# A change to a kernel

A Trainium2 kernel in raw Bass. Each change is traced through the code before it is run; then its result is given, and at the end why.

## The inputs

From the reference program:

~~~python
D_MODEL = 2048
BATCH = 1
SEQ = 256
DEPTH = 1
DEC_BATCH = 8
DEC_SEQ = 1
PAST_LEN = 2048
PAGE_SIZE = 128
MIX_WIDTH = D_MODEL
GLA_WIDTH = MIX_WIDTH // 2
RWKV_WIDTH = MIX_WIDTH - GLA_WIDTH
GLA_HEADS = 4
GLA_DV = GLA_WIDTH // GLA_HEADS
GLA_DK = GLA_DV // 2
GLA_KEY_WIDTH = GLA_HEADS * GLA_DK
GLA_GATE_RANK = 16
GLA_GATE_NORMALIZER = 16.0
GLA_CHUNK = 64
RWKV_HEAD = 64
RWKV_HEADS = RWKV_WIDTH // RWKV_HEAD
RWKV_W_RANK = 64
RWKV_A_RANK = 64
RWKV_G_RANK = 128
GLA_SPLITS = (GLA_KEY_WIDTH, GLA_KEY_WIDTH, GLA_WIDTH, GLA_GATE_RANK, GLA_WIDTH)
RWKV_SPLITS = (RWKV_WIDTH, RWKV_W_RANK, RWKV_WIDTH, RWKV_WIDTH, RWKV_A_RANK, RWKV_G_RANK)
GLA_COLS = sum(GLA_SPLITS)
RWKV_COLS = sum(RWKV_SPLITS)
IN_COLS = GLA_COLS + RWKV_COLS
N_GROUPS = 4
EXPERTS_PER_GROUP = 8
TOP_K_IN_GROUP = 2
EXPERT_FF = 512
NORM_EPS = 1e-6
GLA_NORM_EPS = 1e-5
RWKV_GN_EPS = 64e-5
kernel_name = 'hymba_gla_rwkv7_hmoe_adaln'
~~~

The reference program's inputs, by name, type and shape:

~~~text
x_prompt: float32 [1, 256, 2048]
x_sample: float32 [8, 1, 2048]
state_gla: float32 [1, 8, 4, 128, 256]
state_rwkv: float32 [1, 8, 16, 64, 64]
state_shift: float32 [1, 8, 3328]
c_prompt: float32 [1, 2048]
c_sample: float32 [8, 2048]
w_ada: float32 [1, 2048, 12288]
b_ada: float32 [1, 12288]
norm_mix: float32 [1, 2048]
norm_ffn: float32 [1, 2048]
w_in: float32 [1, 2048, 6416]
gla_gate_w2: float32 [1, 16, 512]
gla_gate_b: float32 [1, 512]
gla_norm: float32 [1, 256]
rwkv_mu: float32 [1, 3328]
rwkv_w0: float32 [1, 1024]
rwkv_w2: float32 [1, 64, 1024]
rwkv_a0: float32 [1, 1024]
rwkv_a2: float32 [1, 64, 1024]
rwkv_g2: float32 [1, 128, 1024]
rwkv_k_k: float32 [1, 1024]
rwkv_k_a: float32 [1, 1024]
rwkv_r_k: float32 [1, 16, 64]
rwkv_gn_w: float32 [1, 1024]
rwkv_gn_b: float32 [1, 1024]
w_out: float32 [1, 2048, 2048]
w_router_group: float32 [1, 2048, 4]
w_router_expert: float32 [1, 2048, 32]
w_exp_gate: float32 [1, 4, 8, 2048, 512]
w_exp_up: float32 [1, 4, 8, 2048, 512]
w_exp_down: float32 [1, 4, 8, 512, 2048]
norm_final: float32 [2048]
w_ada_final: float32 [2048, 4096]
b_ada_final: float32 [4096]
~~~

## The kernel

This version passes the check below. Parts that the changes do not touch are left out, as marked.

~~~python
from contextlib import ExitStack
import numpy as np
import concourse.bass as bass
from concourse import mybir
F32 = mybir.dt.float32
F32R = mybir.dt.float32r
I32 = mybir.dt.int32
ALU = mybir.AluOpType
ACT = mybir.ActivationFunctionType
AX = mybir.AxisListType
P = 128
D = 2048
KD = D // P
NP_ = 256
NS = 8
NT = NP_ + NS
TC = NP_ // P
COND = 1 + NS
CPAD = 32
BANK = 512
GLA_H, GLA_DK, GLA_DV = 4, 128, 256
GATE_RANK = 16
RH, RD = 16, 64
NPAIR = RH // 2
CH = 64
NCH = NP_ // CH
RCOLS = 3328
GCOLS = 3088
NG, NE, FF = 4, 8, 512
NEXP = NG * NE
SLOT = 64
CAP = SLOT - NS
PASSES = -(-NP_ // CAP)
RING = 4096
MIX_SLOTS, MOE_SLOTS = 4, 6
STEPS = 6
NPAIRS = NEXP // 2
EPS, GLA_EPS, GN_EPS = 1e-6, 1e-5, 64e-5
HALF_E = float(np.exp(-0.5))
TQ, TK, TV, TOG, TR, TK7, TV7, TWA, TG7, TGL, NTILE = 0, 4, 8, 16, 24, 32, 40, 48, 49, 50, 51
SHIFT_PARTS = [(0, 0, 0, 1024), (8, 0, 1088, 1024), (16, 0, 2112, 1024), (24, 0, 1024, 64), (24, 64, 3136, 64),
               (25, 0, 3200, 128)]
V_ADA, V_NMIX, V_NFFN, V_NFIN, V_MU, V_GB, V_GN = 0, 128, 144, 160, 176, 202, 206
V_W0, V_A0, V_KK, V_KA, V_RK, V_GW, V_GBI, V_END = 208, 216, 224, 232, 240, 248, 256, 264
M_SH1, M_SC1, M_GT1, M_SH2, M_SC2, M_GT2, M_SHF, M_SCF = range(8)
def hymba_layer(nc, x_prompt, x_sample, state_gla, state_rwkv, state_shift, c_prompt, c_sample,
# ... lines 47 to 52 left out
    with ctx:
        sems = {}
        def S(name):
            if name not in sems:
                sems[name] = ctx.enter_context(nc.semaphore(name))
            return sems[name]
        ONCE = {
            "pe_step": (
                "cT_ps vec_ps shs_ps gl_ps vs_ps ks_ps gz_ps kd_ps gst_ps gs_o os_ps gn_ps kn_ps sv_ps "
                "sr_ps ys_ps lg_ps lgt_ps hsx_ps rk_ps "),
            "act_step": (
                "c_silu h_hi0 h_hi1 gl_hi vs_evac ks_evac g_ln eg kd_e kd_evac gst_evac_a gst_evac gates_act or_evac "
                "gos_evac gla_sq gla_root kk_sq kn_root rate sv_w sv_evac bonus_in sr_evac o_hi0 gn_sq gn_root o_hi1 o_hi2 lg_evac rt_e1 "
                "rt_e2 "),
            "dve_step": (
                "c_zeroed cT_ready vecs_ready shs_ready h_lo0 h_lo1 gl_lo gl_ready g_z g_log kd gla_ms "
                "gla_done kk_raw kn_inv cw kk_done rb_done sv_rest ck_zero y_all "
                "gn_c gn_ms rt_d1 rt_d2 routed cap_ready "),
        }
        def once(name):
            for sem, steps in ONCE.items():
                if name in steps.split():
                    return S(sem), steps.split().index(name) + 1
            raise KeyError(name)
        def sb(name, cols, rows=P, dt=F32):
            return ctx.enter_context(nc.sbuf_tensor(name, [rows, cols], dt))
        sizes = (("ring", (MOE_SLOTS - 1) * RING + KD * NT), ("ht", KD * NT), ("g2", 1024), ("pj", NTILE * NT))
        with ExitStack() as parts:
            ring_r, ht_r, g2_r, pj_r = (parts.enter_context(nc.sbuf_tensor(f"{name}_parts", [P, cols], F32R))
                                  for name, cols in sizes)
        ring, ht_flat, g2, pj_flat = (sb(name, cols) for name, cols in sizes)
        ta = ring[:, MIX_SLOTS * RING:MOE_SLOTS * RING]
        tb = ring[:, 2 * RING:MIX_SLOTS * RING]
        xt = sb("xt", KD * NT)[:].rearrange("p (k n) -> p k n", n=NT)
        ht = ht_flat[:].rearrange("p (k n) -> p k n", n=NT)
        pj = pj_flat[:].rearrange("p (k n) -> p k n", n=NT)
        mod = sb("mod", 8 * KD * COND)[:].rearrange("p (s k n) -> p s k n", s=8, n=COND)
        vecs = sb("vecs", V_END)
        ident = sb("ident", P)
        ones = sb("ones", P)
# ... lines 93 to 105 left out
        gscale = sb("gscale", KD * COND)[:].rearrange("p (k n) -> p k n", n=COND)
        shs = misc[:, 0:26 * NS].rearrange("p (t n) -> p t n", n=NS)
        pb = [ctx.enter_context(nc.psum_tensor(f"pb{i}", [P, BANK], F32)) for i in range(8)]
        x_tok = ta[:, 0:TC * D].rearrange("p (c d) -> p c d", d=D)
        x_row = ta[0:NS, TC * D:TC * D + D]
        c_row = ta[0:COND, TC * D + D:TC * D + 2 * D]
        w_hi = ring_r[:, MIX_SLOTS * RING:(MIX_SLOTS + 1) * RING].rearrange("p (m k c) -> p m k c", m=2, c=P)
        ht_hi = ring_r[:, (MOE_SLOTS - 1) * RING:].rearrange("p (k n) -> p k n", n=NT)
        ht_lo = ht_r[:].rearrange("p (k n) -> p k n", n=NT)
        gl_w = g2[:, 512:768].rearrange("p (k c) -> p k c", c=GATE_RANK)
        gl_lo, gl_hi = (g2_r[:, at:at + 256].rearrange("p (k c) -> p k c", c=GATE_RANK) for at in (512, 768))
# ... lines 117 to 139 left out
        eg = rstd[:, 0:GLA_H * NS]
# ... lines 141 to 146 left out
        def tiles8(flat):
            return flat.rearrange("p (t n) -> p t n", n=NT)
# ... lines 149 to 159 left out
        bp, kp, vp, ltm, mtm, lo, tm, tt, pm, um = bufs
# ... lines 161 to 167 left out
        SI = 8
# ... lines 169 to 172 left out
        def room(cols):
            at[0] += cols
            return pj_flat[:, at[0] - cols:at[0]]
# ... lines 176 to 202 left out
        def slot(s):
            return ring[:, s * RING:(s + 1) * RING]
        def weight_tile(mem, s, m):
            return mem[:, s * RING:(s + 1) * RING].rearrange("p (k c) -> p k c", c=256)[:, :, m * P:(m + 1) * P]
        def ada_src(sec):
            return (w_ada[0, :, sec * D:(sec + 1) * D] if sec < 6 else
                    w_ada_final[:, (sec - 6) * D:(sec - 5) * D]).rearrange("(k p) c -> p k c", p=P)
        IN_ROUND = 4
        IN_TILES = 50
        block = ctx.enter_context(nc.Block())
        class Chain:
            def __init__(self, eng, name):
                self.eng, self.sem, self.n = eng, S(name), 0
            def __call__(self, ins):
                self.n += 1
                ins.then_inc(self.sem, 1)
                self.eng.wait_ge(self.sem, self.n)
        def levels(flat, size):
            v = flat.rearrange("p (b n) -> p b n", n=size)
            return v, v[:, :, size // 2 - 1:size // 2].to_broadcast([P, GLA_H * NP_ // size, size])
        GATHER_BANKS = (7, 0, 1, 7)
        def own(x):
            return x.rearrange("p k (q s) -> p k q s", q=2)[:, :, :, NS:SLOT]
        G_BANKS = ((0, 1, 2, 6), (3, 4, 5, 6))
        LEVELS = 8
        @block.sync
        def _(sp):
            def ada_load(sec):
                src = ada_src(sec)
                for i in range(8):
                    rnd, s = 2 * sec + i // 4, i % 4
                    if rnd > 0:
                        sp.wait_ge(S("ring_free"), MIX_SLOTS * (rnd - 1) + s + 1)
                    sp.dma_start(slot(s).rearrange("p (k c) -> p k c", c=D), src[:, 2 * i:2 * i + 2, :])\
                        .then_inc(S(f"ring_full{s}"), 16)
# ... lines 238 to 257 left out
            def ada_load2(weights, sec, at, peeled=0):
                for i in range(8):
                    s = 1 - i % 2
                    if i < peeled:
                        sp.wait_ge(S("ring_free"), (IN_ROUND + 5) * 4 + 2 if s else (IN_ROUND + 6) * 4 + 1)
                    else:
                        sp.wait_ge(S("r2_free"), (sec - 2) * 8 + (i - 1))
                    src = weights[:, bass.ds(at * D, D)].rearrange("(k p) c -> p k c", p=P)
                    sp.dma_start(slot(s).rearrange("p (k c) -> p k c", c=D), src[:, 2 * i:2 * i + 2, :])\
                        .then_inc(S(f"r2_full{s}"), 16)
# ... lines 268 to 326 left out
        def _(pool):
# ... lines 328 to 341 left out
                link(pool.memset(head_at[r, 14 + h:15 + h], 1.0))
                link(pool.affine_select(out=mincl[r, :], in_=ones[r, 0:CH], compare_op=ALU.is_ge, fill=0.0, base=0,
                                        pattern=[[1, CH]], channel_multiplier=-1))
            assert link.n == N_CONSTS
            for tile, part, col, width in SHIFT_PARTS:
                at = tile * P + part
                pool.dma_start(shift_row[:, at:at + width], state_shift[0, :, col:col + width])\
                    .then_inc(S("shift_in"), 16)
            pool.dma_start(gl_w, w_in[0, :, D:D + GATE_RANK].rearrange("(k p) c -> p k c", p=P)).then_inc(S("shift_in"), 16)
            pool.wait_ge(S("ring_free"), (IN_ROUND + 6) * 4)
            pool.wait_ge(S("in_evac_a"), 25)
            pool.wait_ge(S("in_evac_d"), 25)
            pool.wait_ge(*once("shs_ready"))
            pool.wait_ge(S("so_ps"), 7)
            mix = Chain(pool, "mix_chain")
            rp = pj[:, TR:TG7 + 1, :]
            mix(pool.tensor_tensor(dl[:, :, NP_:NT], shs, rp[:, :, NP_:NT], ALU.subtract))
            pool.tensor_scalar(dl[:, :, 0:1], rp[:, :, 0:1], -1.0, None, ALU.mult)
            mix(pool.tensor_tensor(dl[:, :, 1:NP_], rp[:, :, 0:NP_ - 1], rp[:, :, 1:NP_], ALU.subtract))
# ... lines 361 to 365 left out
            for tile, part, col, width in SHIFT_PARTS:
                at = tile * P + part
                pool.dma_start(ss_prompt[0, :, col:col + width], shift_out[0:1, at:at + width]).then_inc(S("ss_out"), 16)
                pool.dma_start(ss_sample[0, :, col:col + width], shift_out[1:COND, at:at + width])\
                    .then_inc(S("ss_out"), 16)
            pool.wait_ge(S("ss_out"), 16 * 2 * len(SHIFT_PARTS))
            pool.dma_start(wa2[0:RD, :], rwkv_w2[0]).then_inc(S("low_rank_in"), 16)
            pool.dma_start(wa2[RD:P, :], rwkv_a2[0]).then_inc(S("low_rank_in"), 16)
            for h in range(GLA_H):
                pool.dma_start(gs[h], state_gla[0, :, h].rearrange("b k v -> k b v")).then_inc(S(f"sgs_in{h}"), 16)
            pool.wait_ge(*once("gst_evac"))
            pool.dma_start(sg_prompt[0, 0].rearrange("h k v -> k h v"), sg_new).then_inc(S("sg_out"), 16)
            pool.wait_ge(S("sg_out"), 16)
# ... lines 379 to 403 left out
            def over_i(x):
                return x.unsqueeze(1).to_broadcast([P, SI, RD])
            def over_j(x):
                return x.unsqueeze(2).to_broadcast([P, SI, RD])
            state_in = state_rwkv[0].rearrange("b h i j -> (b h) i j")
            state_out = sr_sample[0].rearrange("b h i j -> (b h) i j")
            STEPS = 20
            rs_link = Chain(pool, "rs_chain")
            def sum_keys(x):
                w = RD
                while w > 1:
                    w //= 2
                    rs_link(pool.tensor_tensor(x[:, :, 0:w], x[:, :, 0:w], x[:, :, w:2 * w], ALU.add))
# ... lines 417 to 445 left out
            def out_lo(n, ks):
                pool.wait_ge(*once(f"o_hi{n}"))
                pool.tensor_tensor(ht_lo[:, ks, :], ht[:, ks, :], ht_hi[:, ks, :].bitcast(F32), ALU.subtract)\
                    .then_inc(S("out_lo"), 1)
            def out_weight_lo(t):
                pool.wait_ge(S("w_hi"), IN_TILES + t + 1)
                s, m = t // 2 % 4, t % 2
                pool.tensor_tensor(weight_tile(ring_r, s, m), weight_tile(ring, s, m), w_hi[:, m].bitcast(F32),
                                   ALU.subtract).then_inc(S("w_lo"), 1)
# ... lines 455 to 474 left out
        def _(act):
            act.wait_ge(S("c_in"), 32)
            act.activation(c_row, c_row, ACT.Silu).then_inc(once("c_silu")[0], 1)
            act.dma_start(x_tok, x_prompt[0].rearrange("(c p) d -> p c d", p=P)).then_inc(S("x_in"), 16)
            act.dma_start(x_row, x_sample[:, 0, :]).then_inc(S("x_in"), 16)
            rows = [[b_ada[0], b_ada_final],
                    [norm_mix[0], norm_ffn[0], norm_final, rwkv_mu[0, 0:1024], rwkv_mu[0, 1088:2112],
# ... lines 482 to 501 left out
            act.dma_start(gw2, gla_gate_w2[0]).then_inc(S("vec_in"), 16)
            def square(sem, out, in_):
                act.activation(out, in_, ACT.Square).then_inc(S(sem), 1)
            def root(n):
                act.wait_ge(S("ms_sum"), n)
                act.activation(rstd, rstd, ACT.Sqrt).then_inc(S("rms_root"), 1)
            def ada(sec):
                n = sec
                if isinstance(sec, int) and sec < 2:
                    act.wait_ge(S("ring_free"), (2 * sec + 2) * 4)
                else:
                    act.wait_ge(S("r2_free"), (sec - 2) * 8 + 8)
                act.wait_ge(S("ada_tr"), n)
                act.copy(ada_row[:], pb[7][:]).then_inc(S("ada_evac"), 1)
            ada(M_SH1)
            for k in range(KD):
                act.wait_ge(S("xT_ps"), k + 1)
                act.copy(xt[:, k, :], pb[2 + k % 4][:, 0:NT]).then_inc(S("xT_evac"), 1)
            act.wait_ge(S("xT_evac"), KD)
            square("norm_sq", ht[:, :, :], xt[:, :, :])
            root(1)
            ada(M_SC1)
            for k in range(8, KD):
                act.wait_ge(S("mod_g"), 1)
                act.activation(ht[:, k, 0:NP_], ht[:, k, 0:NP_], ACT.Identity, bias=mod[:, M_SH1, k, 0:1],
                               scale=gscale[:, k, 0:1]).then_inc(S("h_act"), 1)
            act.wait_ge(S("h_dve"), 1)
            act.wait_ge(S("h_act"), KD - 8)
            for i in range(2):
                k8 = slice(8 * i, 8 * i + 8)
                act.copy(ht_hi[:, k8, :], ht[:, k8, :]).then_inc(once(f"h_hi{i}")[0], 1)
            act.wait_ge(S("shift_in"), 16 * (len(SHIFT_PARTS) + 1))
            act.copy(gl_hi, gl_w).then_inc(once("gl_hi")[0], 1)
            def weight_hi(g, t):
                s, m = t // 2, t % 2
                if m:
                    act.wait_ge(S("ring_free"), (g + IN_ROUND) * 4 + s)
                else:
                    act.wait_ge(S(f"ring_full{s}"), (g + IN_ROUND + 1) * 16)
                    act.wait_ge(S("in_ps"), g * 4 + s)
                act.copy(w_hi[:, m], weight_tile(ring, s, m)).then_inc(S("w_hi"), 1)
            weight_hi(0, 0)
            with act.Fori(0, 6) as g:
                for t in range(8):
                    weight_hi(g + (t + 1) // 8, (t + 1) % 8)
                    if t % 2 == 0:
                        act.wait_ge(S("in_ps"), g * 4 + t // 2 + 1)
                        act.copy(pj[:, bass.ds(g * 8 + t, 1), :], pb[t % 4][:, 0:NT].rearrange("p (o n) -> p o n", o=1))\
                            .then_inc(S("in_evac_a"), 1)
            weight_hi(6, 1)
            act.wait_ge(S("in_ps"), 25)
            act.copy(pj[:, TWA, :], pb[0][:, 0:NT]).then_inc(S("in_evac_a"), 1)
            for b in range(7):
                act.wait_ge(S("so_ps"), b + 1)
                n = min(BANK, RCOLS - b * BANK)
                act.copy(shift_out[:, b * BANK:b * BANK + n], pb[3 + b % 2][0:COND, 0:n]).then_inc(S("so_evac"), 1)
            for b in range(4):
                act.wait_ge(S("vt_ps"), b + 1)
# ... lines 560 to 562 left out
            for b in range(2):
                last = act.copy(v_row[:, b * BANK:(b + 1) * BANK], pb[4 + b][0:NS, :])
            last.then_inc(once("vs_evac")[0], 1)
            act.wait_ge(*once("ks_ps"))
            act.copy(k_row, pb[0][0:NS, :]).then_inc(once("ks_evac")[0], 1)
            act.wait_ge(*once("g_z"))
            link = Chain(act, "act_chain")
            link(act.activation(l4, z4, ACT.Abs))
            link(act.activation(l4, l4, ACT.Exp, scale=-1.0))
            act.activation(l4, l4, ACT.Ln, bias=1.0).then_inc(once("g_ln")[0], 1)
            act.wait_ge(*once("g_log"))
            act.activation(eg.rearrange("p (h b) -> p h b", b=NS), z4[:, :, NP_:NT], ACT.Exp).then_inc(once("eg")[0], 1)
            for l in range(LEVELS):
                act.wait_ge(S("lv_d"), l + 1)
                link(act.activation(e_flat, e_flat, ACT.Abs))
                act.activation(e_flat, e_flat, ACT.Exp, scale=-1.0).then_inc(S("lv_e"), 1)
            act.wait_ge(S("lv_qk"), LEVELS)
            for h in range(GLA_H):
                last = act.activation(e_flat[:, h * NP_:(h + 1) * NP_], cum4[:, h, :], ACT.Exp, scale=-1.0,
                                      bias=cum4[:, h, NP_ - 1:NP_])
            last.then_inc(once("kd_e")[0], 1)
            act.wait_ge(*once("kd_ps"))
            for c in range(TC):
                last = act.copy(kd_tok[:, c, :], pb[4 + c][:])
            last.then_inc(once("kd_evac")[0], 1)
            ada(2)
            act.wait_ge(S("ss_out"), 16 * 2 * len(SHIFT_PARTS))
            for b in range(4):
                act.wait_ge(S("go_ps"), b + 1)
                act.copy(ht[:, 2 * b:2 * b + 2, 0:NP_], pb[b][:].rearrange("p (t n) -> p t n", n=NP_))\
                    .then_inc(S("go_evac"), 1)
            act.wait_ge(*once("gst_ps"))
            act.wait_ge(*once("kd_e"))
            act.copy(sg_new[:, 0:2, :], pb[4][:].rearrange("p (h e) -> p h e", e=GLA_DV)).then_inc(once("gst_evac_a")[0], 1)
            act.wait_ge(*once("gst_evac_a"))
# ... lines 598 to 648 left out
            def tiles(bank):
                return pb[bank][:].rearrange("p (j n) -> p j n", n=P)
# ... lines 651 to 686 left out
            def out_hi(n, ks):
                act.copy(ht_hi[:, ks, :], ht[:, ks, :]).then_inc(once(f"o_hi{n}")[0], 1)
            def out_weight_hi(t):
                s, m = t // 2 % 4, t % 2
                act.wait_ge(S(f"wo_full{s}"), 16 * (t // 8 + 1))
                if t >= 2:
                    act.wait_ge(S("out_ps"), t - 1)
                act.copy(w_hi[:, m], weight_tile(ring, s, m)).then_inc(S("w_hi"), 1)
# ... lines 695 to 707 left out
            def scale_upper(n, sh):
                for k in range(8, KD):
                    act.wait_ge(S("mod_g"), n)
                    act.activation(ht[:, k, 0:NP_], ht[:, k, 0:NP_], ACT.Identity, bias=mod[:, sh, k, 0:1],
                                   scale=gscale[:, k, 0:1]).then_inc(S("h_act"), 1)
# ... lines 713 to 730 left out
            def moe_gather_out(n, b):
                act.wait_ge(S("m_ga"), n * 4 + (b + 1))
                act.copy(own(xg[:, 4 * b:4 * b + 4, :]), own(pb[GATHER_BANKS[b]][:].rearrange("p (k s) -> p k s", s=P)))\
                    .then_inc(S("m_xga"), 1)
# ... lines 735 to 767 left out
        def _(dve):
            link = Chain(dve, "dve_chain")
            dve.memset(ct, 0.0).then_inc(once("c_zeroed")[0], 1)
            dve.wait_ge(*once("cT_ps"))
            dve.wait_ge(*once("c_zeroed"))
            dve.tensor_copy(ct[:, :, 0:COND], pb[0][:, 0:KD * COND].rearrange("p (k n) -> p k n", n=COND))\
                .then_inc(once("cT_ready")[0], 1)
            dve.wait_ge(S("iotas"), 2)
            link(dve.tensor_tensor(idx_x, idx_f, idx_p, ALU.bitwise_xor))
# ... lines 777 to 784 left out
            dve.wait_ge(*once("vec_ps"))
            dve.tensor_copy(vecs[:], pb[1][:, 0:V_END]).then_inc(once("vecs_ready")[0], 1)
            dve.wait_ge(*once("vecs_ready"))
            dve.tensor_scalar(om_ka[:], vecs[:, V_KA:V_KA + 8], -1.0, 1.0, ALU.mult, ALU.add)
            def vec(at, n, m):
                return vecs[:, at:at + n].unsqueeze(2).to_broadcast([P, n, m])
            def rms_start(n):
                dve.wait_ge(S("ms_ps"), n)
                dve.tensor_scalar(rstd, pb[0][:, 0:NT], 1.0 / D, EPS, ALU.mult, ALU.add).then_inc(S("ms_sum"), 1)
                dve.wait_ge(S("rms_root"), n)
                link(dve.reciprocal(rstd, rstd))
                link(dve.tensor_tensor(ht[:, :, :], xt[:, :, :], rstd.unsqueeze(1).to_broadcast([P, KD, NT]), ALU.mult))
            def modulate(n, norm, sc, sh):
                dve.scalar_tensor_tensor(out=gscale[:, :, :], in0=mod[:, sc], scalar=1.0, in1=vec(norm, KD, COND),
                                         op0=ALU.add, op1=ALU.mult).then_inc(S("mod_g"), 1)
                dve.wait_ge(S("mod_g"), n)
                for k in range(8):
                    dve.tensor_scalar(ht[:, k, 0:NP_], ht[:, k, 0:NP_], gscale[:, k, 0:1], mod[:, sh, k, 0:1],
                                      ALU.mult, ALU.add)
                link(dve.tensor_tensor(ht[:, :, NP_:NT], ht[:, :, NP_:NT], gscale[:, :, 1:COND], ALU.mult))
                dve.tensor_tensor(ht[:, :, NP_:NT], ht[:, :, NP_:NT], mod[:, sh, :, 1:COND], ALU.add)\
                    .then_inc(S("h_dve"), 1)
            def ada(sec):
                n = sec
                dve.wait_ge(S("ada_tr"), n + 1)
                src = pb[6][:].rearrange("p (j g r) -> p g j r", j=4, g=4)[:, :, :, 0:COND]
                dst = mod[:, bass.ds(sec, 1)].rearrange("p o (g j) r -> p (o g) j r", g=4)
                b = vecs[:, bass.ds(sec * KD + V_ADA, KD)].rearrange("p (g j) -> p g j", g=4)
                dve.tensor_tensor(dst, src, b.unsqueeze(3).to_broadcast([P, 4, 4, COND]), ALU.add)\
                    .then_inc(S("ada_mod"), 1)
            ada(M_SH1)
            rms_start(1)
            ada(M_SC1)
            dve.wait_ge(S("ada_mod"), 2)
            modulate(1, V_NMIX, M_SC1, M_SH1)
            dve.wait_ge(*once("shs_ps"))
            dve.tensor_copy(shs, pb[5][:, 0:26 * NS].rearrange("p (t n) -> p t n", n=NS)).then_inc(once("shs_ready")[0], 1)
            for i in range(2):
                k8 = slice(8 * i, 8 * i + 8)
                dve.wait_ge(*once(f"h_hi{i}"))
                dve.tensor_tensor(ht_lo[:, k8, :], ht[:, k8, :], ht_hi[:, k8, :].bitcast(F32), ALU.subtract)\
                    .then_inc(once(f"h_lo{i}")[0], 1)
            dve.wait_ge(*once("gl_hi"))
            dve.tensor_tensor(gl_lo, gl_w, gl_hi.bitcast(F32), ALU.subtract).then_inc(once("gl_lo")[0], 1)
            def weight_lo(g, t):
                s, m = t // 2, t % 2
                dve.wait_ge(S("w_hi"), g * 8 + t + 1)
                dve.tensor_tensor(weight_tile(ring_r, s, m), weight_tile(ring, s, m), w_hi[:, m].bitcast(F32), ALU.subtract).then_inc(S("w_lo"), 1)
            weight_lo(0, 0)
            with dve.Fori(0, 6) as g:
                for t in range(8):
                    weight_lo(g + (t + 1) // 8, (t + 1) % 8)
                    if t % 2:
                        dve.wait_ge(S("ring_free"), g * 4 + IN_ROUND * 4 + t // 2 + 1)
                        dve.tensor_copy(pj[:, bass.ds(g * 8 + t, 1), :],
                                        pb[t % 4][:, 0:NT].rearrange("p (o n) -> p o n", o=1)).then_inc(S("in_evac_d"), 1)
            weight_lo(6, 1)
            dve.wait_ge(*once("gl_ps"))
            dve.tensor_copy(pj[0:GATE_RANK, TGL, :], pb[2][0:GATE_RANK, 0:NT]).then_inc(once("gl_ready")[0], 1)
            dve.wait_ge(S("ring_free"), (IN_ROUND + 6) * 4 + 1)
            dve.tensor_copy(pj[:, TG7, :], pb[1][:, 0:NT]).then_inc(S("in_evac_d"), 1)
            dve.wait_ge(*once("gz_ps"))
            for h in range(GLA_H):
                last = dve.tensor_scalar(z4[:, h, :], pb[h][:, 0:NT], vecs[:, V_GB + h:V_GB + h + 1], None, ALU.add)
            last.then_inc(once("g_z")[0], 1)
            link(dve.tensor_scalar(pj[:, TQ:TQ + 4, :], pj[:, TQ:TQ + 4, :], GLA_DK ** -0.5, None, ALU.mult))
            dve.memset(at0[:, :, 0:P], 0.0)
            link(dve.memset(at1, 0.0))
            dve.wait_ge(*once("g_ln"))
            link(dve.scalar_tensor_tensor(out=z4, in0=z4, scalar=0.0, in1=l4, op0=ALU.min, op1=ALU.subtract))
            dve.tensor_scalar(z4, z4, 1.0 / 16.0, None, ALU.mult).then_inc(once("g_log")[0], 1)
            dve.wait_ge(*once("g_log"))
            for h in range(GLA_H):
                last = dve.tensor_tensor_scan(cum4[:, h, :], ones[:, 0:1].to_broadcast([P, NP_]), z4[:, h, 0:NP_], 0.0,
                                              ALU.mult, ALU.add)
            link(last)
            dve.wait_ge(*once("eg"))
            def level_diff(l):
                b, ref = levels(cum, NP_ >> l)
                e, _ = levels(e_flat, NP_ >> l)
                dve.tensor_tensor(e, b, ref, ALU.subtract).then_inc(S("lv_d"), 1)
            level_diff(0)
            e4 = e_flat.rearrange("p (h n) -> p h n", n=NP_)
# ... lines 868 to 889 left out
            dve.tensor_tensor(k4, pj[:, TK:TK + 4, 0:NP_], e4, ALU.mult).then_inc(once("kd")[0], 1)
# ... lines 891 to 953 left out
            def pr(x):
                return x[:, :, 0:NP_]
# ... lines 956 to 968 left out
            def masks(m, count):
                return m.unsqueeze(1).to_broadcast([P, count, m.shape[1]])
            def tiles(bank):
                return pb[bank][:].rearrange("p (j n) -> p j n", n=P)
# ... lines 973 to 1068 left out
            def first_max(x, n, top, one_hot):
                link(dve.tensor_reduce(top, x, axis=AX.X, op=ALU.max))
                c = pick[:, :, 0:n]
                link(dve.tensor_tensor(c, x, top.unsqueeze(2).to_broadcast([P, 3, n]), ALU.is_equal))
                link(dve.scalar_tensor_tensor(out=c, in0=c, scalar=-64.0, in1=eight[:, 0:n].unsqueeze(1).to_broadcast([P, 3, n]),
                                              op0=ALU.mult, op1=ALU.add))
                link(dve.tensor_reduce(least, c, axis=AX.X, op=ALU.min))
                link(dve.tensor_tensor(one_hot, c, least.unsqueeze(2).to_broadcast([P, 3, n]), ALU.is_equal))
# ... lines 1077 to 1123 left out
            def moe_dispatch(n, t):
                for q in range(2):
                    for c in range(TC):
                        last = dve.tensor_scalar(disp[:, c, q * SLOT:(q + 1) * SLOT], slot_no[:, 0, :],
                                                 slots[:, c, bass.ds(t * 2 + q, 1)], None, ALU.is_equal)
                last.then_inc(S("m_dp"), 1)
            def moe_gather_out(n, b):
                dve.wait_ge(S("m_ga"), n * 4 + (b + 1))
                dve.tensor_copy(own(xg[:, 4 * b:4 * b + 4, :]), own(pb[GATHER_BANKS[b]][:].rearrange("p (k s) -> p k s", s=P)))\
                    .then_inc(S("m_xgd"), 1)
            def moe_add(t):
                for k in range(KD):
                    dve.wait_ge(S("m_sc"), t * KD + (k + 1))
                    dve.tensor_tensor(ht[:, k, :], ht[:, k, :], pb[2 + k % 4][:, 0:NT], ALU.add).then_inc(S("m_add"), 1)
# ... lines 1138 to 1173 left out
            for k in range(KD):
                dve.wait_ge(S("m_last"), k + 1)
                dve.tensor_tensor(ht[:, k, :], ht[:, k, :], pb[2 + k % 4][:, 0:NT], ALU.add).then_inc(S("m_done"), 1)
            dve.wait_ge(S("m_done"), KD)
            for k in range(KD):
                dve.scalar_tensor_tensor(out=xt[:, k, 0:NP_], in0=ht[:, k, 0:NP_], scalar=mod[:, M_GT2, k, 0:1],
                                         in1=xt[:, k, 0:NP_], op0=ALU.mult, op1=ALU.add)
            link(dve.tensor_tensor(ht[:, :, NP_:NT], ht[:, :, NP_:NT], mod[:, M_GT2, :, 1:COND], ALU.mult))
            dve.tensor_tensor(xt[:, :, NP_:NT], xt[:, :, NP_:NT], ht[:, :, NP_:NT], ALU.add).then_inc(S("x2"), 1)
            rms_start(3)
            modulate(3, V_NFIN, M_SCF, M_SHF)
# ... lines 1185 to 1189 left out
                dve.tensor_copy(dst, pb[1 + b % 4][0:dst.shape[0], :]).then_inc(S("yo_evac"), 1)
        @block.tensor
        def _(pe):
            pe.wait_ge(S("consts"), N_CONSTS)
            pe.wait_ge(*once("c_silu"))
            for k in range(KD):
                last = pe.transpose(pb[0][:, k * COND:(k + 1) * COND], c_row[:, k * P:(k + 1) * P], ident[0:COND, 0:COND])
            last.then_inc(once("cT_ps")[0], 1)
            def sum_squares(n):
                pe.wait_ge(S("norm_sq"), n)
                for k in range(KD):
                    last = pe.matmul(pb[0][:, 0:NT], ones[:], ht[:, k, :], start=(k == 0), stop=(k == KD - 1))
                last.then_inc(S("ms_ps"), 1)
            def ada_piece(sec, i):
                if i == 0:
                    pe.wait_ge(S("ada_evac"), sec)
                if isinstance(sec, int) and sec < 2:
                    s, full, free = i % 4, "ring_full", "ring_free"
                    pe.wait_ge(S(f"ring_full{s}"), (2 * sec + i // 4 + 1) * 16)
                else:
                    s, full, free = 1 - i % 2, "r2_full", "r2_free"
                    pe.wait_ge(S(f"r2_full{s}"), (sec - 2) * 64 + (i // 2 + 1) * 16)
                w = slot(s).rearrange("p (k c) -> p k c", c=D)
                for j in range(2):
                    k = 2 * i + j
                    for g in range(4):
                        last = pe.matmul(pb[7][g * CPAD:(g + 1) * CPAD, :], ct[:, k, :],
                                         w[:, j, g * BANK:(g + 1) * BANK], start=(k == 0), stop=(k == KD - 1))
                last.then_inc(S(free), 1)
            def ada_turn(sec):
                pe.wait_ge(S("ada_evac"), sec + 1)
                pe.wait_ge(S("ada_mod"), sec)
                for j in range(4):
                    last = pe.transpose(pb[6][:, j * P:(j + 1) * P], ada_row[:, j * P:(j + 1) * P], ident[:])
                last.then_inc(S("ada_tr"), 1)
            pe.wait_ge(*once("cT_ready"))
            for i in range(8):
                ada_piece(M_SH1, i)
            pe.wait_ge(S("vec_in"), 16 * N_VEC)
            for g, (at, n) in enumerate(((V_ADA, 128), (V_NMIX, 80), (V_W0, 56))):
                last = pe.transpose(pb[1][:, at:at + n], vec_rows[0:n, g, :], ident[0:n, 0:n])
            last.then_inc(once("vec_ps")[0], 1)
            ada_turn(M_SH1)
            pe.wait_ge(S("x_in"), 32)
            for k in range(KD):
                if k >= 4:
                    pe.wait_ge(S("xT_evac"), k - 3)
                bank = pb[2 + k % 4]
                for c in range(TC):
                    pe.transpose(bank[:, c * P:(c + 1) * P], x_tok[:, c, k * P:(k + 1) * P], ident[:])
                pe.transpose(bank[:, NP_:NT], x_row[:, k * P:(k + 1) * P], ident[0:NS, 0:NS]).then_inc(S("xT_ps"), 1)
            sum_squares(1)
            for i in range(8):
                ada_piece(M_SC1, i)
            ada_turn(M_SC1)
            pe.wait_ge(S("shift_in"), 16 * (len(SHIFT_PARTS) + 1))
            for t in range(26):
                last = pe.transpose(pb[5][:, t * NS:(t + 1) * NS], shift_row[:, t * P:(t + 1) * P], ident[0:NS, 0:NS])
            last.then_inc(once("shs_ps")[0], 1)
            def project(out, hi, lo, first=0, end=KD):
                for k in range(first, end):
                    pe.matmul(out, hi[:, k, :], ht_lo[:, k, :], start=(k == 0), stop=False)
                    pe.matmul(out, lo[:, k, :], ht_hi[:, k, :], start=False, stop=False)
                    last = pe.matmul(out, hi[:, k, :], ht_hi[:, k, :], start=False, stop=(k == KD - 1))
                return last
            pe.wait_ge(*once("h_lo1"))
            def in_tile(g, t):
                s, m = t // 2, t % 2
                pe.wait_ge(S("w_lo"), g * 8 + t + 1)
                taken = S("in_evac_d" if m else "in_evac_a")
                if t >= 4:
                    pe.wait_ge(taken, g * 4 + (t - 4) // 2 + 1)
                elif isinstance(g, int):
                    pe.wait_ge(taken, g * 4 + (t - 4) // 2 + 1)
                else:
                    pe.wait_ge(taken, g * 4)
                project(pb[t % 4][:, 0:NT], w_hi[:, m], weight_tile(ring_r, s, m)).then_inc(S("ring_free" if m else "in_ps"), 1)
            with pe.Fori(0, 6) as g:
                for t in range(8):
                    in_tile(g, t)
            pe.wait_ge(*once("gl_lo"))
            pe.wait_ge(S("in_evac_a"), 24)
            project(pb[2][0:GATE_RANK, 0:NT], gl_hi, gl_lo).then_inc(once("gl_ps")[0], 1)
            for t in range(2):
                in_tile(6, t)
            for b in range(7):
# ... lines 1276 to 1285 left out
            for c in range(TC):
                for t in range(8):
                    last = pe.transpose(pb[2 * c + t // 4][:, (t % 4) * P:(t % 4 + 1) * P],
                                        pj[:, TV + t, c * P:(c + 1) * P], ident[:])
                    if t % 4 == 3:
                        last.then_inc(S("vt_ps"), 1)
            pe.wait_ge(*once("shs_ready"))
            for t in range(8):
                last = pe.transpose(pb[4 + t // 4][0:NS, (t % 4) * P:(t % 4 + 1) * P], pj[:, TV + t, NP_:NT], ident[:])
# ... lines 1295 to 1298 left out
            last.then_inc(once("ks_ps")[0], 1)
            pe.wait_ge(*once("gl_ready"))
            pe.wait_ge(*once("ks_evac"))
            pe.wait_ge(S("vt_evac"), 4)
            for h in range(GLA_H):
                last = pe.matmul(pb[h][:, 0:NT], gw2[:, h * GLA_DK:(h + 1) * GLA_DK], pj[0:GATE_RANK, TGL, :],
                                 start=True, stop=True)
            last.then_inc(once("gz_ps")[0], 1)
            pe.wait_ge(*once("g_z"))
            for l in range(LEVELS + 1):
                if l < LEVELS:
# ... lines 1310 to 1390 left out
            def head_sums(src, ps_sem, free_sem, base=0, banks=(0, 1, 2, 3)):
                n = len(banks)
                for t in range(8):
                    if t >= n:
                        pe.wait_ge(S(free_sem), base + t - n + 1)
                    pe.matmul(pb[banks[t % n]][:, 0:NT], bones[:], src[:, t, :], start=True, stop=True)\
                        .then_inc(S(ps_sem), 1)
            def head_rows(bank, src):
                for t in range(8):
                    last = pe.matmul(pb[bank][0:RH, 0:NT], head_at[:, 14 - 2 * t:14 - 2 * t + RH], src[:, t, :],
                                     start=(t == 0), stop=(t == 7))
                return last
            def spread(bank, rows, t):
                return pe.matmul(pb[bank][:, 0:NT], spread_to[:, t * P:(t + 1) * P], rows, start=True, stop=True)
# ... lines 1405 to 1424 left out
            def four(bank, lhs, rhs, start=True, stop=True):
                for j in range(4):
                    last = pe.matmul(pb[bank][:, j * P:(j + 1) * P], lhs[:, j, :], rhs[:, j, :], start=start, stop=stop)
                return last
            def turn(bank, x):
                for j in range(4):
                    last = pe.transpose(pb[bank][:, j * P:(j + 1) * P], x[:, j, :], ident[:])
                return last
            def twice(x):
                return x.unsqueeze(1).to_broadcast([P, 2, CH])
# ... lines 1435 to 1510 left out
            def out_tile(t, first=0, end=KD):
                return project(pb[4 + t % 4][:, 0:NT], w_hi[:, t % 2], weight_tile(ring_r, t // 2 % 4, t % 2), first, end)
# ... lines 1513 to 1565 left out
            def moe_gather(n, b):
                bank = pb[GATHER_BANKS[b]]
                for j in range(4):
                    for c in range(TC):
                        last = pe.matmul(bank[:, j * P:(j + 1) * P], h_tok[:, c, 4 * b + j, :], disp[:, c, :],
                                         start=(c == 0), stop=(c == TC - 1))
                last.then_inc(S("m_ga"), 1)
            def scatter_tile(k):
                out = pb[2 + k % 4][:, 0:NT]
                pe.matmul(out, y_lo[:, k * P:(k + 1) * P], pwt, start=True, stop=False)
                return pe.matmul(out, y_hi[:, k * P:(k + 1) * P], pwt, start=False, stop=True)
            def moe_scatter(t, ks):
                for k in ks:
                    if k >= 4:
                        pe.wait_ge(S("m_add"), t * KD + (k - 3))
                    scatter_tile(k).then_inc(S("m_sc"), 1)
# ... lines 1582 to 1670 left out
N_VEC = 2 + 11 + 7 + 1
N_CONSTS = 12
_OUTS = [("y_prompt", (1, NP_, D)), ("y_sample", (NS, 1, D)), ("sg_prompt", (1, 1, GLA_H, GLA_DK, GLA_DV)),
         ("sr_prompt", (1, 1, RH, RD, RD)), ("ss_prompt", (1, 1, RCOLS)), ("sg_sample", (1, NS, GLA_H, GLA_DK, GLA_DV)),
         ("sr_sample", (1, NS, RH, RD, RD)), ("ss_sample", (1, NS, RCOLS))]
def kernel(**inputs):
# ... lines 1677 to 1680 left out
    for name, value in inputs.items():
        a = np.ascontiguousarray(value)
        arrays[f"in_{name}"] = a
        args[name] = nc.dram_tensor(f"in_{name}", a.shape, mybir.dt.from_np(a.dtype), kind="ExternalInput").ap()
    for name, shape in _OUTS:
        args[name] = nc.dram_tensor(f"out_{name}", shape, F32, kind="ExternalOutput").ap()
    args["scratch"] = nc.dram_tensor("vector_scratch", (48, 1024), F32, kind="Internal").ap()
# ... lines 1688 to 1691 left out
~~~

## The check

Each version is built for the chip and then run in the instruction-level simulator with its race detector on. The run must end, and the outputs must be finite and agree with the reference within bounds. A version can fail by a data race, a semaphore race, a deadlock, NaN or inf, wrong values, a read of memory that it has not written, or a refusal by the build. The simulator fills memory that was never written with NaN and refuses most reads of bytes that still belong to an earlier tile.

## Change 1, to the kernel above

~~~diff
--- before.py
+++ after.py
@@ -61,11 +61,11 @@
                 "cT_ps vec_ps shs_ps gl_ps vs_ps ks_ps gz_ps kd_ps gst_ps gs_o os_ps gn_ps kn_ps sv_ps "
                 "sr_ps ys_ps lg_ps lgt_ps hsx_ps rk_ps "),
             "act_step": (
-                "c_silu h_hi0 h_hi1 gl_hi vs_evac ks_evac g_ln eg kd_e kd_evac gst_evac_a gst_evac gates_act or_evac "
+                "c_silu gl_hi vs_evac ks_evac g_ln eg kd_e kd_evac gst_evac_a gst_evac gates_act or_evac "
                 "gos_evac gla_sq gla_root kk_sq kn_root rate sv_w sv_evac bonus_in sr_evac o_hi0 gn_sq gn_root o_hi1 o_hi2 lg_evac rt_e1 "
                 "rt_e2 "),
             "dve_step": (
-                "c_zeroed cT_ready vecs_ready shs_ready h_lo0 h_lo1 gl_lo gl_ready g_z g_log kd gla_ms "
+                "c_zeroed cT_ready vecs_ready shs_ready gl_lo gl_ready g_z g_log kd gla_ms "
                 "gla_done kk_raw kn_inv cw kk_done rb_done sv_rest ck_zero y_all "
                 "gn_c gn_ms rt_d1 rt_d2 routed cap_ready "),
         }
@@ -348,6 +348,9 @@
                 pool.dma_start(shift_row[:, at:at + width], state_shift[0, :, col:col + width])\
                     .then_inc(S("shift_in"), 16)
             pool.dma_start(gl_w, w_in[0, :, D:D + GATE_RANK].rearrange("(k p) c -> p k c", p=P)).then_inc(S("shift_in"), 16)
+            pool.wait_ge(S("w_hi"), 1)
+            pool.tensor_tensor(weight_tile(ring_r, 0, 0), weight_tile(ring, 0, 0), w_hi[:, 0].bitcast(F32), ALU.subtract)\
+                .then_inc(S("w_lo"), 1)
             pool.wait_ge(S("ring_free"), (IN_ROUND + 6) * 4)
             pool.wait_ge(S("in_evac_a"), 25)
             pool.wait_ge(S("in_evac_d"), 25)
@@ -513,25 +516,21 @@
                     act.wait_ge(S("r2_free"), (sec - 2) * 8 + 8)
                 act.wait_ge(S("ada_tr"), n)
                 act.copy(ada_row[:], pb[7][:]).then_inc(S("ada_evac"), 1)
-            ada(M_SH1)
             for k in range(KD):
                 act.wait_ge(S("xT_ps"), k + 1)
                 act.copy(xt[:, k, :], pb[2 + k % 4][:, 0:NT]).then_inc(S("xT_evac"), 1)
-            act.wait_ge(S("xT_evac"), KD)
-            square("norm_sq", ht[:, :, :], xt[:, :, :])
+            for q in range(4):
+                act.wait_ge(S("xT_evac"), 4 * q + 4)
+                square("norm_sq", ht[:, 4 * q:4 * q + 4, :], xt[:, 4 * q:4 * q + 4, :])
             root(1)
+            ada(M_SH1)
             ada(M_SC1)
-            for k in range(8, KD):
-                act.wait_ge(S("mod_g"), 1)
-                act.activation(ht[:, k, 0:NP_], ht[:, k, 0:NP_], ACT.Identity, bias=mod[:, M_SH1, k, 0:1],
-                               scale=gscale[:, k, 0:1]).then_inc(S("h_act"), 1)
-            act.wait_ge(S("h_dve"), 1)
-            act.wait_ge(S("h_act"), KD - 8)
-            for i in range(2):
-                k8 = slice(8 * i, 8 * i + 8)
-                act.copy(ht_hi[:, k8, :], ht[:, k8, :]).then_inc(once(f"h_hi{i}")[0], 1)
-            act.wait_ge(S("shift_in"), 16 * (len(SHIFT_PARTS) + 1))
-            act.copy(gl_hi, gl_w).then_inc(once("gl_hi")[0], 1)
+            def upper(q):
+                for k in range(4 * q, 4 * q + 4):
+                    act.activation(ht[:, k, 0:NP_], ht[:, k, 0:NP_], ACT.Identity, bias=mod[:, M_SH1, k, 0:1],
+                                   scale=gscale[:, k, 0:1]).then_inc(S("h_act"), 1)
+            def hi(q):
+                act.copy(ht_hi[:, 4 * q:4 * q + 4, :], ht[:, 4 * q:4 * q + 4, :]).then_inc(S("h_hi"), 1)
             def weight_hi(g, t):
                 s, m = t // 2, t % 2
                 if m:
@@ -540,7 +539,19 @@
                     act.wait_ge(S(f"ring_full{s}"), (g + IN_ROUND + 1) * 16)
                     act.wait_ge(S("in_ps"), g * 4 + s)
                 act.copy(w_hi[:, m], weight_tile(ring, s, m)).then_inc(S("w_hi"), 1)
+            act.wait_ge(S("mod_g"), 1)
+            upper(2)
+            act.wait_ge(S("h_dve"), 1)
+            hi(0)
+            upper(3)
             weight_hi(0, 0)
+            act.wait_ge(S("h_low"), 1)
+            hi(1)
+            act.wait_ge(S("h_act"), KD - 8)
+            hi(2)
+            hi(3)
+            act.wait_ge(S("shift_in"), 16 * (len(SHIFT_PARTS) + 1))
+            act.copy(gl_hi, gl_w).then_inc(once("gl_hi")[0], 1)
             with act.Fori(0, 6) as g:
                 for t in range(8):
                     weight_hi(g + (t + 1) // 8, (t + 1) % 8)
@@ -812,25 +823,34 @@
                 b = vecs[:, bass.ds(sec * KD + V_ADA, KD)].rearrange("p (g j) -> p g j", g=4)
                 dve.tensor_tensor(dst, src, b.unsqueeze(3).to_broadcast([P, 4, 4, COND]), ALU.add)\
                     .then_inc(S("ada_mod"), 1)
+            rms_start(1)
             ada(M_SH1)
-            rms_start(1)
             ada(M_SC1)
             dve.wait_ge(S("ada_mod"), 2)
-            modulate(1, V_NMIX, M_SC1, M_SH1)
+            dve.scalar_tensor_tensor(out=gscale[:, :, :], in0=mod[:, M_SC1], scalar=1.0, in1=vec(V_NMIX, KD, COND),
+                                     op0=ALU.add, op1=ALU.mult).then_inc(S("mod_g"), 1)
+            dve.wait_ge(S("mod_g"), 1)
+            link(dve.tensor_tensor(ht[:, :, NP_:NT], ht[:, :, NP_:NT], gscale[:, :, 1:COND], ALU.mult))
+            dve.tensor_tensor(ht[:, :, NP_:NT], ht[:, :, NP_:NT], mod[:, M_SH1, :, 1:COND], ALU.add)
+            for k in range(8):
+                last = dve.tensor_scalar(ht[:, k, 0:NP_], ht[:, k, 0:NP_], gscale[:, k, 0:1], mod[:, M_SH1, k, 0:1],
+                                         ALU.mult, ALU.add)
+                if k == 3:
+                    last.then_inc(S("h_dve"), 1)
+            last.then_inc(S("h_low"), 1)
+            for q in range(4):
+                k4_ = slice(4 * q, 4 * q + 4)
+                dve.wait_ge(S("h_hi"), q + 1)
+                dve.tensor_tensor(ht_lo[:, k4_, :], ht[:, k4_, :], ht_hi[:, k4_, :].bitcast(F32), ALU.subtract)\
+                    .then_inc(S("h_lo"), 1)
             dve.wait_ge(*once("shs_ps"))
             dve.tensor_copy(shs, pb[5][:, 0:26 * NS].rearrange("p (t n) -> p t n", n=NS)).then_inc(once("shs_ready")[0], 1)
-            for i in range(2):
-                k8 = slice(8 * i, 8 * i + 8)
-                dve.wait_ge(*once(f"h_hi{i}"))
-                dve.tensor_tensor(ht_lo[:, k8, :], ht[:, k8, :], ht_hi[:, k8, :].bitcast(F32), ALU.subtract)\
-                    .then_inc(once(f"h_lo{i}")[0], 1)
-            dve.wait_ge(*once("gl_hi"))
-            dve.tensor_tensor(gl_lo, gl_w, gl_hi.bitcast(F32), ALU.subtract).then_inc(once("gl_lo")[0], 1)
             def weight_lo(g, t):
                 s, m = t // 2, t % 2
                 dve.wait_ge(S("w_hi"), g * 8 + t + 1)
                 dve.tensor_tensor(weight_tile(ring_r, s, m), weight_tile(ring, s, m), w_hi[:, m].bitcast(F32), ALU.subtract).then_inc(S("w_lo"), 1)
-            weight_lo(0, 0)
+            dve.wait_ge(*once("gl_hi"))
+            dve.tensor_tensor(gl_lo, gl_w, gl_hi.bitcast(F32), ALU.subtract).then_inc(once("gl_lo")[0], 1)
             with dve.Fori(0, 6) as g:
                 for t in range(8):
                     weight_lo(g + (t + 1) // 8, (t + 1) % 8)
@@ -1196,7 +1216,7 @@
                 last = pe.transpose(pb[0][:, k * COND:(k + 1) * COND], c_row[:, k * P:(k + 1) * P], ident[0:COND, 0:COND])
             last.then_inc(once("cT_ps")[0], 1)
             def sum_squares(n):
-                pe.wait_ge(S("norm_sq"), n)
+                pe.wait_ge(S("norm_sq"), n + 3)
                 for k in range(KD):
                     last = pe.matmul(pb[0][:, 0:NT], ones[:], ht[:, k, :], start=(k == 0), stop=(k == KD - 1))
                 last.then_inc(S("ms_ps"), 1)
@@ -1223,22 +1243,41 @@
                     last = pe.transpose(pb[6][:, j * P:(j + 1) * P], ada_row[:, j * P:(j + 1) * P], ident[:])
                 last.then_inc(S("ada_tr"), 1)
             pe.wait_ge(*once("cT_ready"))
-            for i in range(8):
-                ada_piece(M_SH1, i)
+            def x_turn(q):
+                for k in range(4 * q, 4 * q + 4):
+                    if k >= 4:
+                        pe.wait_ge(S("xT_evac"), k - 3)
+                    bank = pb[2 + k % 4]
+                    for c in range(TC):
+                        pe.transpose(bank[:, c * P:(c + 1) * P], x_tok[:, c, k * P:(k + 1) * P], ident[:])
+                    pe.transpose(bank[:, NP_:NT], x_row[:, k * P:(k + 1) * P], ident[0:NS, 0:NS]).then_inc(S("xT_ps"), 1)
+            def x_squares(q):
+                pe.wait_ge(S("norm_sq"), q + 1)
+                for k in range(4 * q, 4 * q + 4):
+                    last = pe.matmul(pb[0][:, 0:NT], ones[:], ht[:, k, :], start=(k == 0), stop=(k == KD - 1))
+                return last
+            ada_piece(M_SH1, 0)
+            pe.wait_ge(S("x_in"), 32)
+            x_turn(0)
+            ada_piece(M_SH1, 1)
+            x_turn(1)
+            ada_piece(M_SH1, 2)
+            x_turn(2)
+            ada_piece(M_SH1, 3)
+            x_turn(3)
+            ada_piece(M_SH1, 4)
+            x_squares(0)
+            ada_piece(M_SH1, 5)
+            x_squares(1)
+            ada_piece(M_SH1, 6)
+            x_squares(2)
+            x_squares(3).then_inc(S("ms_ps"), 1)
+            ada_piece(M_SH1, 7)
             pe.wait_ge(S("vec_in"), 16 * N_VEC)
             for g, (at, n) in enumerate(((V_ADA, 128), (V_NMIX, 80), (V_W0, 56))):
                 last = pe.transpose(pb[1][:, at:at + n], vec_rows[0:n, g, :], ident[0:n, 0:n])
             last.then_inc(once("vec_ps")[0], 1)
             ada_turn(M_SH1)
-            pe.wait_ge(S("x_in"), 32)
-            for k in range(KD):
-                if k >= 4:
-                    pe.wait_ge(S("xT_evac"), k - 3)
-                bank = pb[2 + k % 4]
-                for c in range(TC):
-                    pe.transpose(bank[:, c * P:(c + 1) * P], x_tok[:, c, k * P:(k + 1) * P], ident[:])
-                pe.transpose(bank[:, NP_:NT], x_row[:, k * P:(k + 1) * P], ident[0:NS, 0:NS]).then_inc(S("xT_ps"), 1)
-            sum_squares(1)
             for i in range(8):
                 ada_piece(M_SC1, i)
             ada_turn(M_SC1)
@@ -1246,13 +1285,14 @@
             for t in range(26):
                 last = pe.transpose(pb[5][:, t * NS:(t + 1) * NS], shift_row[:, t * P:(t + 1) * P], ident[0:NS, 0:NS])
             last.then_inc(once("shs_ps")[0], 1)
-            def project(out, hi, lo, first=0, end=KD):
+            def project(out, hi, lo, first=0, end=KD, as_split=False):
                 for k in range(first, end):
+                    if as_split and k % 4 == 0:
+                        pe.wait_ge(S("h_lo"), k // 4 + 1)
                     pe.matmul(out, hi[:, k, :], ht_lo[:, k, :], start=(k == 0), stop=False)
                     pe.matmul(out, lo[:, k, :], ht_hi[:, k, :], start=False, stop=False)
                     last = pe.matmul(out, hi[:, k, :], ht_hi[:, k, :], start=False, stop=(k == KD - 1))
                 return last
-            pe.wait_ge(*once("h_lo1"))
             def in_tile(g, t):
                 s, m = t // 2, t % 2
                 pe.wait_ge(S("w_lo"), g * 8 + t + 1)
@@ -1263,7 +1303,7 @@
                     pe.wait_ge(taken, g * 4 + (t - 4) // 2 + 1)
                 else:
                     pe.wait_ge(taken, g * 4)
-                project(pb[t % 4][:, 0:NT], w_hi[:, m], weight_tile(ring_r, s, m)).then_inc(S("ring_free" if m else "in_ps"), 1)
+                project(pb[t % 4][:, 0:NT], w_hi[:, m], weight_tile(ring_r, s, m), as_split=(t == 0)).then_inc(S("ring_free" if m else "in_ps"), 1)
             with pe.Fori(0, 6) as g:
                 for t in range(8):
                     in_tile(g, t)
~~~

### Trace

1. The diff, in order.
- `ONCE`: `h_hi0 h_hi1` leave `act_step`; `h_lo0 h_lo1` leave `dve_step`.
- Pool: after the `gl_w` DMA, wait `w_hi` 1, subtract on weight tile (slot 0, m 0), increment `w_lo`.
- Act: `ada(M_SH1)` goes behind `root(1)`; squares come in four parts on `norm_sq`; `upper`/`hi` work by quarters (`h_act`, `h_hi`); `weight_hi(0, 0)` moves before `hi(1)`; `gl_hi` moves later.
- DVE: `rms_start(1)` first; modulation written out (`mod_g`, `h_dve`, `h_low`); quarter residues on `h_lo`; the `shs` copy moves later; `weight_lo(0, 0)` is removed.
- PE: `sum_squares` waits `n + 3`; x transposes (banks 2 to 5) and squares (bank 0) interleave with `ada_piece` (bank 7); `project` gains `as_split` waits on `h_lo`.

2. Step counters. The code order of act steps is `c_silu`, `gl_hi`, `vs_evac`, matching the shortened list. DVE steps run `cT_ready`, `vecs_ready`, `shs_ready`, `gl_lo`, also matching. `gl_hi` is now 2 and `gl_lo` 5 on both sides, because `once` computes them.

3. Do the early PE stages deadlock? `ada_piece(M_SH1, 0)` waits `ada_evac` 0. `x_turn(0)` fills banks 2 to 5; `x_turn(1)` at k=4 waits `xT_evac` 1, and Act now starts with those copies instead of `ada`. Square q waits `xT_evac` 4q+4: 4, 8, 12, 16. `x_squares(3)` increments `ms_ps`; DVE `rms_start(1)` produces `ms_sum`, Act takes the root. Then Act `ada(M_SH1)` waits `ring_free` 8, which PE reaches at piece 7 without needing `ada_evac`. `ada_turn` waits `ada_evac` 1. No cycle.

4. Banks. Bank 0 held the transposed `c`; DVE copies it before `cT_ready`, and PE passes that wait first. The bank 0 accumulation (k 0 to 15) interleaves with bank 7 accumulation. Does one group's start clear the other's bits? The Trainium skill's PSUM page limits the clearing to one 2 KiB bank, so the two groups are independent.

5. `norm_sq` ends at 4 after the first norm; call 2 of `sum_squares` waits 5 and call 3 waits 6, consistent with one increment per later norm. Later squares are partly in unprinted lines, but `square` itself increments once.

6. Modulation. DVE sample columns are written before the k=0..3 prompt columns; k=3 increments `h_dve`. `hi(0)` waits `h_dve` 1, `hi(1)` waits `h_low` 1, `hi(2)` and `hi(3)` follow `h_act` 8. `upper(2)` waits `mod_g` 1, which follows the linked rstd product. Samples for k 8..15 are covered by the earlier `h_dve` wait. Totals of `h_dve` (1), `h_act` (8) and `mod_g` (1) are unchanged for later norms.

7. Residues. `dve.wait_ge(S("h_hi"), q + 1)` precedes each in-place subtraction on `ht`. PE at k = 0, 4, 8, 12 waits `h_lo` 1, 2, 3, 4 in tile t == 0, before the first read of that quarter; later tiles follow in order on PE. `ht_hi` covers the old `x_row` and `c_row` bytes, whose PE reads ended before `ms_ps`. That closes the aliasing.

8. Operands of the Pool subtraction: ring and `w_hi` are SBUF, so the rule against PSUM on that engine is not touched. The same form is already used in `out_weight_lo`. Slot 0 data reached SBUF before `w_hi` 1, since Act waits `ring_full0` at (0 + 5)·16 = 80 before `weight_hi(0, 0)`.

9. Now the counter `w_lo`. The old code had one incrementer in this phase, DVE, giving 1, 2, 3 in tile order. The new one has Pool for tile (0,0) and DVE for the rest. The first DVE loop trip, g=0 t=0, runs `weight_lo(0, 1)`: `dve.wait_ge(S("w_hi"), g * 8 + t + 1)` is `w_hi` ≥ 2. Is that wait ordered after Pool's subtraction? The second `w_hi` increment comes from Act `weight_hi(0, 1)`, which has m=1 and waits only `ring_free` ≥ (0 + 4)·4 + 0 = 16. Those 16 are the pieces of the two ada sections (2·8), all freed before any `in_tile`. No Act wait before it concerns Pool's subtraction: `h_low`, `h_act`, and `shift_in` 112, whose DMAs Pool issued before its subtraction. DVE's other waits are `h_hi` 4, `shs_ps` and `gl_hi`; none follows it either.

10. Consequence. Pool's increment and DVE's tile (0,1) increment are unordered. PE's `in_tile(0, 0)` waits `w_lo` ≥ 0·8 + 0 + 1 = 1. Either increment can meet it. If DVE's arrives first, PE reads `weight_tile(ring_r, 0, 0)` while Pool is still writing it. For t=1 the wait is 2; DVE's `weight_lo(0, 2)` needs `w_hi` 3, hence `in_ps` 1, hence tile 0 done on PE, so 2 needs both increments. The defect is thus at the wait for 1.

11. Would timing hide it? Act has `hi(1)` to `hi(3)`, `gl_hi` and one more weight copy between the two `w_hi` increments, so Pool probably finishes first and the numbers would be right. But Pool is slower at two-input work, and probable timing is not an order: no line joins Pool to the DVE increment. A detector working by ordering sees it regardless of time.

12. Secondary effect. Act `weight_hi(0, 2)` overwrites `w_hi[:, 0]` after `in_ps` 1. Pool's read of it is ordered only through PE's wait for `w_lo` 1, so the same ambiguity opens a data hazard there and on slot 0. Both descend from the semaphore.

13. Ranking. Steps 2 to 8 close. The fault present on every schedule is the ambiguous wait `w_lo` ≥ 1, with increments from two unordered engines; the memory hazards follow from it. The forecast is a semaphore race on `w_lo`, with a data-race report as the nearest alternative.

Verdict before the run: it fails with a semaphore race (chance of passing: 6 in 100).

### Result

The version failed with a semaphore race.

~~~text
SemaphoreRace: DVE (I-2021) increments semaphore 135:w_lo from 1 to 2 and is not ordered after PE (I-3608)'s wait for it >= 1, which can be met by Pool (I-628) (incremented it to 1) and also by this update: on hardware the wait may pass after either.
~~~

## Trying a fix

Steps 9 and 10 found this fault. Pool (I-628) is the subtraction on tile (0,0), PE (I-3608) the `w_lo` ≥ 1 wait of `in_tile(0, 0)`, and DVE (I-2021) the increment of tile (0,1). A repair can order DVE's increment after Pool's; a DVE wait ahead of its loop does so.

~~~diff
--- before.py
+++ after.py
@@ -852,4 +852,5 @@
             dve.wait_ge(*once("gl_hi"))
             dve.tensor_tensor(gl_lo, gl_w, gl_hi.bitcast(F32), ALU.subtract).then_inc(once("gl_lo")[0], 1)
+            dve.wait_ge(S("w_lo"), 1)
             with dve.Fori(0, 6) as g:
                 for t in range(8):
~~~

Only Pool can meet DVE's new wait, since DVE's own increments follow it. DVE's step to 2 is then ordered after the increment that PE's wait counted, and that wait also covers Pool's use of slot 0 and `w_hi`. All totals stay. Pool needs only `w_hi` 1, which Act gives before waiting on `h_low`, so no cycle appears. The remaining risk is a second fault in the reordered start, such as an alias in left-out lines. Chance of passing: 85 in 100.

The patched version passed the check.

The run confirms that the DVE wait clears the reported race and that no other fault shows in the simulator; the patched version was not run on a chip. The patch cures the fault: DVE's first increment of `w_lo` now follows Pool's. It gives up the overlap of Pool's tile (0,0) with DVE's tile (0,1). A separate semaphore for Pool's tile, waited for by PE, with the counts adjusted, would be another place to mend.

## Why change 1 failed

The deciding rule concerns a wait for at least a count: an increment that it did not count is safe when it is ordered after the wait, or after the increments that the wait counted. Change 1 left DVE's first increment ordered after neither. Before the change DVE was the sole incrementer in this phase, in tile order.

A chip could be harmed (not run): the Trainium skill's architecture page says that engines run in parallel and that unsynchronized access is a real hazard. If DVE's increment came first, PE could read slot 0 while it still held whole weights rather than residues. The simulated schedule had Pool first, so harm depends on timing.

The trace in hindsight. The trace's forecast was right, and steps 9 and 10 decided it. One claim in step 10 is false: the wait for 2 does not need both increments. If DVE's increment for tile (0,1) lets PE through the wait for 1, PE's tile 0 gives `in_ps` 1, Act's `weight_hi(0, 2)` gives `w_hi` 3, and DVE's `weight_lo(0, 2)` takes `w_lo` to 2 without Pool. Tile 0 being done on PE shows only that some increment arrived. The forecast does not depend on this claim.

The result bears on step 11's doubt: Pool did come first, and the checker objected anyway. Step 12's secondary hazard, `w_hi[:, 0]` overwritten after `in_ps` 1, is absent from the patched version, because PE's wait for `w_lo` 1 can now be met only after Pool's subtraction. Step 5 leaned on left-out lines for the later squares; the patched version keeps that code.

To carry over. When one step of a counted sequence moves to another engine but still increments the same semaphore, check, for each wait on that semaphore, that every increment which the wait does not count is ordered after the wait or after the increments that it counts.
